# Rescheduling of the row-block transposes, the first loads and weight splits, and the memory-attention softmax loop in a hand-synchronised transformer layer

A Trainium2 kernel in raw Bass, reviewed for correctness before it was run.

## The reference

~~~python
import math
import jax, jax.numpy as jnp
from jax import lax
import numpy as np
D_MODEL = 1024
BATCH = 1
SEQ = 512
DEPTH = 1
MEM_LEN = 256
ATT_W = D_MODEL // 2
ATT_HD = 64
ATT_HEADS = ATT_W // ATT_HD
DILATED = ((128, 1), (512, 4), (2048, 16))
BLK = 128
ML_W = D_MODEL // 2
ML_HEADS = 4
ML_HD = ML_W // ML_HEADS
CHUNK = 128
CONV_K = 4
MIX_W = ATT_W + ML_W
SPLITS = [ATT_W, 2 * ATT_W, 3 * ATT_W, 3 * ATT_W + 2 * ML_W, 3 * ATT_W + 3 * ML_W, 3 * ATT_W + 4 * ML_W]
W_IN = 3 * ATT_W + 4 * ML_W + 2 * ML_HEADS
XA_HEADS = 4
XA_HD = D_MODEL // XA_HEADS
D_FF = ((8 * D_MODEL // 3 + 255) // 256) * 256
REL_BUCKETS = 32
REL_MAX_DIST = 2048
ALPHA = (2 * DEPTH) ** 0.25
BETA = (8 * DEPTH) ** -0.25
LN_EPS = 1e-5
NEG = -1e30
kernel_name = 'hymba_dilated_mlstm_macaron_deepnorm'
def layer_norm(x, g, b):
    xf = x.astype(jnp.float32)
    mu = jnp.mean(xf, -1, keepdims=True)
    var = jnp.mean(jnp.square(xf - mu), -1, keepdims=True)
    y = (xf - mu) * lax.rsqrt(var + LN_EPS)
    return (y * g.astype(jnp.float32) + b.astype(jnp.float32)).astype(x.dtype)
def swiglu(x, w_gate, w_up, w_down):
    return (jax.nn.silu(x @ w_gate) * (x @ w_up)) @ w_down
def t5_bucket(dist):
    exact = REL_BUCKETS // 2
    df = jnp.maximum(dist, 1).astype(jnp.float32)
    large = exact + (jnp.log(df / exact) / math.log(REL_MAX_DIST / exact) * (REL_BUCKETS - exact)).astype(jnp.int32)
    large = jnp.minimum(large, REL_BUCKETS - 1)
    return jnp.where(dist < exact, dist, large)
def band_offsets():
    qi = jnp.arange(BLK)[:, None]
    ki = jnp.arange(2 * BLK)[None, :]
    return qi + BLK - ki, ki
def branch_bias(rel_table, dilation, n_keys):
    off, _ = band_offsets()
    bucket = t5_bucket(dilation * jnp.clip(off, 0, n_keys))
    return jnp.transpose(rel_table.astype(jnp.float32)[bucket], (2, 0, 1))
def banded_attention(q, k, v, bias, n_keys):
    B, H, R, M, E = q.shape
    nb = M // BLK
    blocks = lambda t: t.reshape(B, H, R, nb, BLK, E)
    shift = lambda t: jnp.concatenate([jnp.zeros_like(t[:, :, :, :1]), t[:, :, :, :-1]], axis=3)
    qb, kb, vb = blocks(q), blocks(k), blocks(v)
    kk = jnp.concatenate([shift(kb), kb], axis=4)
    vv = jnp.concatenate([shift(vb), vb], axis=4)
    logits = jnp.einsum('bhrnqe,bhrnke->bhrnqk', qb, kk).astype(jnp.float32) * (ATT_HD ** -0.5)
    logits = logits + bias[:, None, None]
    off, ki = band_offsets()
    band = (off >= 0) & (off <= n_keys)
    valid = band[None] & ((jnp.arange(nb)[:, None, None] > 0) | (ki[None] >= BLK))
    logits = jnp.where(valid, logits, NEG)
    mx = jnp.max(logits, -1, keepdims=True)
    p = jnp.exp(logits - mx)
    s = jnp.sum(p, -1)
    o = jnp.einsum('bhrnqk,bhrnke->bhrnqe', p, vv) / s[..., None]
    lse = mx[..., 0] + jnp.log(s)
    return o.reshape(B, H, R, M, E), lse.reshape(B, H, R, M)
def dilated_branch(q, k, v, rel_table, window, dilation):
    B, H, S, E = q.shape
    span = dilation * BLK
    s_pad = -(-S // span) * span
    m_len = s_pad // dilation
    n_keys = window // dilation
    def fold(t):
        t = jnp.pad(t, ((0, 0), (0, 0), (0, s_pad - S), (0, 0)))
        return t.reshape(B, H, m_len, dilation, E).transpose(0, 1, 3, 2, 4)
    o, lse = banded_attention(fold(q), fold(k), fold(v), branch_bias(rel_table, dilation, n_keys), n_keys)
    o = o.transpose(0, 1, 3, 2, 4).reshape(B, H, s_pad, E)[:, :, :S]
    lse = lse.transpose(0, 1, 3, 2).reshape(B, H, s_pad)[:, :, :S]
    return o, lse
def dilated_attention(q, k, v, rel_table):
    outs, lses = [], []
    for window, dilation in DILATED:
        o, l = dilated_branch(q, k, v, rel_table, window, dilation)
        outs.append(o)
        lses.append(l)
    wts = jax.nn.softmax(jnp.stack(lses, 0), axis=0)
    return jnp.sum(wts[..., None] * jnp.stack(outs, 0), 0)
def causal_conv(x, w, b):
    S = x.shape[1]
    xp = jnp.pad(x, ((0, 0), (CONV_K - 1, 0), (0, 0)))
    y = b
    for j in range(CONV_K):
        y = y + xp[:, j:j + S] * w[j]
    return y
def mlstm(q, k, v, ig, fg):
    B, H, S, E = q.shape
    nc = S // CHUNK
    ch = lambda t: t.reshape(B, H, nc, CHUNK, E)
    q, k, v = ch(q), ch(k) * (E ** -0.5), ch(v)
    ig = ig.astype(jnp.float32).reshape(B, H, nc, CHUNK)
    logf = jax.nn.log_sigmoid(fg.astype(jnp.float32)).reshape(B, H, nc, CHUNK)
    b = jnp.cumsum(logf, -1)
    g = b[..., -1]
    a = g[..., None] - b + ig
    m_loc = jnp.max(a, -1)
    wa = jnp.exp(a - m_loc[..., None])
    c_loc = jnp.einsum('bhcl,bhcld,bhcle->bhcde', wa, v, k)
    n_loc = jnp.einsum('bhcl,bhcle->bhce', wa, k)
    def step(carry, inp):
        c, n, m = carry
        g_c, cl, nl, ml = inp
        m_new = jnp.maximum(g_c + m, ml)
        sp = jnp.exp(g_c + m - m_new)
        sl = jnp.exp(ml - m_new)
        c_new = sp[..., None, None] * c + sl[..., None, None] * cl
        n_new = sp[..., None] * n + sl[..., None] * nl
        return (c_new, n_new, m_new), (c, n, m)
    init = (jnp.zeros((B, H, E, E), jnp.float32), jnp.zeros((B, H, E), jnp.float32), jnp.zeros((B, H), jnp.float32))
    mv = lambda t: jnp.moveaxis(t, 2, 0)
    _, (c_prev, n_prev, m_prev) = lax.scan(step, init, (mv(g), mv(c_loc), mv(n_loc), mv(m_loc)))
    c_prev = jnp.moveaxis(c_prev, 0, 2)
    n_prev = jnp.moveaxis(n_prev, 0, 2)
    m_prev = jnp.moveaxis(m_prev, 0, 2)
    causal = jnp.tril(jnp.ones((CHUNK, CHUNK), bool))
    d_log = jnp.where(causal, b[..., :, None] - b[..., None, :] + ig[..., None, :], -jnp.inf)
    e_log = b + m_prev[..., None]
    m_t = jnp.maximum(e_log, jnp.max(d_log, -1))
    d_w = jnp.exp(d_log - m_t[..., None])
    e_w = jnp.exp(e_log - m_t)
    s_qk = jnp.einsum('bhcte,bhcse->bhcts', q, k) * d_w
    num = e_w[..., None] * jnp.einsum('bhcde,bhcte->bhctd', c_prev, q) + jnp.einsum('bhcts,bhcsd->bhctd', s_qk, v)
    den = e_w * jnp.einsum('bhce,bhcte->bhct', n_prev, q) + jnp.sum(s_qk, -1)
    h = num / jnp.maximum(jnp.abs(den), jnp.exp(-m_t))[..., None]
    return h.reshape(B, H, S, E)
def head_norm(h, g, n_heads):
    B, S, W = h.shape
    hf = h.astype(jnp.float32).reshape(B, S, n_heads, W // n_heads)
    mu = jnp.mean(hf, -1, keepdims=True)
    var = jnp.mean(jnp.square(hf - mu), -1, keepdims=True)
    y = ((hf - mu) * lax.rsqrt(var + LN_EPS)).reshape(B, S, W)
    return y * g.astype(jnp.float32)
def hybrid_mixer(x, w_in, conv_w, conv_b, ig_b, fg_b, ml_g, w_out, rel_table):
    B, S, _ = x.shape
    proj = x @ w_in
    qa, ka, va, qk_m, vm, om, gates = jnp.split(proj, SPLITS, axis=-1)
    heads = lambda t, h: t.reshape(B, S, h, -1).transpose(0, 2, 1, 3)
    att = dilated_attention(heads(qa, ATT_HEADS), heads(ka, ATT_HEADS), heads(va, ATT_HEADS), rel_table)
    att = att.transpose(0, 2, 1, 3).reshape(B, S, ATT_W).astype(x.dtype)
    qk_m = jax.nn.silu(causal_conv(qk_m, conv_w, conv_b))
    qm, km = jnp.split(qk_m, 2, axis=-1)
    ig = (gates[..., :ML_HEADS] + ig_b).transpose(0, 2, 1)
    fg = (gates[..., ML_HEADS:] + fg_b).transpose(0, 2, 1)
    h = mlstm(heads(qm, ML_HEADS), heads(km, ML_HEADS), heads(vm, ML_HEADS), ig, fg)
    h = h.transpose(0, 2, 1, 3).reshape(B, S, ML_W)
    h = jax.nn.sigmoid(om.astype(jnp.float32)) * h
    h = head_norm(h, ml_g, ML_HEADS).astype(x.dtype)
    return jnp.concatenate([att, h], axis=-1) @ w_out
def memory_attention(x, mem, wq, wkv, wo):
    B, S, _ = x.shape
    L = mem.shape[1]
    q = (x @ wq).reshape(B, S, XA_HEADS, XA_HD)
    kv = (mem @ wkv).reshape(B, L, 2, XA_HEADS, XA_HD)
    k, v = kv[:, :, 0], kv[:, :, 1]
    logits = jnp.einsum('bshe,bmhe->bhsm', q, k).astype(jnp.float32) * (XA_HD ** -0.5)
    p = jax.nn.softmax(logits, axis=-1)
    o = jnp.einsum('bhsm,bmhe->bshe', p, v).reshape(B, S, D_MODEL).astype(x.dtype)
    return o @ wo
def setup_inputs(seed: int = 0) -> dict:
    key = jax.random.key(seed)
    ks = jax.random.split(key, 20)
    f32 = jnp.float32
    nrm = lambda k, shape, scale: jax.random.normal(k, shape, f32) * scale
    return {
        'x': nrm(ks[0], (BATCH, SEQ, D_MODEL), 1.0),
        'mem': nrm(ks[1], (BATCH, MEM_LEN, D_MODEL), 1.0),
        'rel_bias': nrm(ks[2], (REL_BUCKETS, ATT_HEADS), 0.1),
        'ln_g': 1.0 + nrm(ks[3], (DEPTH, 4, D_MODEL), 0.02),
        'ln_b': nrm(ks[4], (DEPTH, 4, D_MODEL), 0.02),
        'ffn_w_gate': nrm(ks[5], (DEPTH, 2, D_MODEL, D_FF), D_MODEL ** -0.5),
        'ffn_w_up': nrm(ks[6], (DEPTH, 2, D_MODEL, D_FF), D_MODEL ** -0.5),
        'ffn_w_down': nrm(ks[7], (DEPTH, 2, D_FF, D_MODEL), BETA * D_FF ** -0.5),
        'w_in': nrm(ks[8], (DEPTH, D_MODEL, W_IN), D_MODEL ** -0.5),
        'conv_w': nrm(ks[9], (DEPTH, CONV_K, 2 * ML_W), CONV_K ** -0.5),
        'conv_b': nrm(ks[10], (DEPTH, 2 * ML_W), 0.02),
        'ig_bias': nrm(ks[11], (DEPTH, ML_HEADS), 0.1),
        'fg_bias': jnp.linspace(3.0, 6.0, ML_HEADS, dtype=f32)[None] + nrm(ks[12], (DEPTH, ML_HEADS), 0.1),
        'ml_norm_g': 1.0 + nrm(ks[13], (DEPTH, ML_W), 0.02),
        'w_out': nrm(ks[14], (DEPTH, MIX_W, D_MODEL), BETA * MIX_W ** -0.5),
        'xq_w': nrm(ks[15], (DEPTH, D_MODEL, D_MODEL), D_MODEL ** -0.5),
        'xkv_w': nrm(ks[16], (DEPTH, D_MODEL, 2 * D_MODEL), D_MODEL ** -0.5),
        'xo_w': nrm(ks[17], (DEPTH, D_MODEL, D_MODEL), BETA * D_MODEL ** -0.5),
    }
def reference(x, mem, rel_bias, ln_g, ln_b, ffn_w_gate, ffn_w_up, ffn_w_down, w_in, conv_w, conv_b,
              ig_bias, fg_bias, ml_norm_g, w_out, xq_w, xkv_w, xo_w):
    for l in range(DEPTH):
        x = layer_norm(ALPHA * x + 0.5 * swiglu(x, ffn_w_gate[l, 0], ffn_w_up[l, 0], ffn_w_down[l, 0]), ln_g[l, 0], ln_b[l, 0])
        x = layer_norm(ALPHA * x + hybrid_mixer(x, w_in[l], conv_w[l], conv_b[l], ig_bias[l], fg_bias[l],
                                                ml_norm_g[l], w_out[l], rel_bias), ln_g[l, 1], ln_b[l, 1])
        x = layer_norm(ALPHA * x + memory_attention(x, mem, xq_w[l], xkv_w[l], xo_w[l]), ln_g[l, 2], ln_b[l, 2])
        x = layer_norm(ALPHA * x + 0.5 * swiglu(x, ffn_w_gate[l, 1], ffn_w_up[l, 1], ffn_w_down[l, 1]), ln_g[l, 3], ln_b[l, 3])
    return x
_drawn_inputs = setup_inputs
def setup_inputs(seed=0):
    import zlib
    import numpy as np
    out = dict(_drawn_inputs(seed))
    spreads = {}
    factors = {'rel_bias': 8.0, 'conv_b': 8.0, 'ig_bias': 8.0, 'ml_norm_g': 8.0}
    for name, (base, spread) in spreads.items():
        noise = np.random.default_rng([zlib.crc32(name.encode()), seed]).standard_normal(out[name].shape)
        drawn = base * np.exp(spread * noise) if base else spread * noise
        out[name] = __import__('jax').numpy.asarray(drawn.astype(out[name].dtype))
    for name, factor in factors.items():
        out[name] = (out[name] * factor).astype(out[name].dtype)
    return out
~~~

## The kernel before

This version passed the check below.

Parts that the change does not touch are left out, as marked.

~~~python
import math
from contextlib import ExitStack
import concourse.bass as bass
from concourse import mybir
F32 = mybir.dt.float32
F32R = mybir.dt.float32r
ALU = mybir.AluOpType
ACT = mybir.ActivationFunctionType
AXX = mybir.AxisListType.X
P = 128
LN_EPS = 1e-5
ALPHA = 2 ** 0.25
RAW = 3
SPL = 6
AHEAD = 4
TAIL = 4
PTS = 5
def lin(const, per, i):
    return const if i is None else const + i * per
class Steps:
    def __init__(self, eng, sem):
        self.eng, self.sem, self.base, self.k = eng, sem, 0, 0
    def inc(self, ins):
        self.k += 1
        ins.then_inc(self.sem, 1)
    def link(self, ins):
        self.inc(ins)
        self.eng.wait_ge(self.sem, self.base + self.k)
# ... lines 29 to 34 left out
def macaron_layer(nc, x, mem, rel_bias, ln_g, ln_b, w_gate, w_up, w_down, w_in, conv_w, conv_b,
                  ig_bias, fg_bias, ml_g, w_out, xq_w, xkv_w, xo_w, onehot, lnm, bias_rows, out):
    S, D = x.shape[1], x.shape[2]
    FF = w_gate.shape[3]
    KT = D // P
    NB = S // P
    MB = mem.shape[1] // P
    FT = FF // P
    AH = rel_bias.shape[1]
    AW = D // 2
    HD = AW // AH
    PAIRS = AH // 2
    MH = ig_bias.shape[1]
    MW = D // 2
    XH = 4
    XSCALE = (D // XH) ** -0.5
    CK = conv_w.shape[1]
    DIST = onehot.shape[1]
    NA = AH * NB
    NX = XH * NB
    assert (S, D, MB, MW // MH, KT, HD, CK) == (512, 1024, 2, P, 8, 64, 4)
    assert FT % 3 == 1 and (FT - TAIL) % SPL == 0 and SPL == 2 * RAW
    U_VA = 3 * FT
    U_QK = U_VA + 4
    U_C0 = U_QK + 2 * PAIRS
    U_VM = U_C0 + 2
    U_C1 = U_VM + 4
    U_OM = U_C1 + 2
    U_C2 = U_OM + 4
    U_XK = U_C2 + 4
    U_WO = U_XK + KT
    U_XV = U_WO + KT
    U_XQ = U_XV + KT
    U_XO = U_XQ + KT
    U_F2 = U_XO + KT
    U_END = U_F2 + 3 * FT
    U_FFN = [0, U_F2]
    SPLIT_STEPS = [9, 10, 12, 13]
    DOWN = [(2 * FT, FT, 0), (U_WO, KT, FT), (U_XO, KT, FT + KT), (U_F2 + 2 * FT, FT, FT + 2 * KT)]
    U_CONV = [U_C0, U_C0 + 1, U_C1, U_C1 + 1, U_C2, U_C2 + 1, U_C2 + 2, U_C2 + 3]
    G_QK = NB
    G_C0 = G_QK + 2 * PAIRS
    G_VM = G_C0 + 2
    G_C1 = G_VM + NB
    G_OM = G_C1 + 2
    G_C2 = G_OM + NB
    G_CONV = [G_C0, G_C0 + 1, G_C1, G_C1 + 1, G_C2, G_C2 + 1, G_C2 + 2, G_C2 + 3]
    ctx = ExitStack()
    with ctx:
        KB = 1024
        start = -(-nc.sbuf_base // 64) * 64
        size = (nc.sbuf_usable_end - start) // 64 * 64 - 64
        ctx.enter_context(nc.sbuf_tensor("slab", [P, (size + start - nc.sbuf_base) // 4], F32))
# ... lines 88 to 143 left out
        XTF = [0, ar + 121 * KB // 2]
# ... lines 145 to 169 left out
        ps = [ctx.enter_context(nc.psum_tensor(f"ps{b}", [P, 512], F32)) for b in range(8)]
        def sem(name):
            return ctx.enter_context(nc.semaphore(name))
# ... lines 173 to 240 left out
        xk_ev = sem("xk_ev")
        xq_ev = sem("xq_ev")
        xl_ready = sem("xl_ready")
        xm_done = sem("xm_done")
        xe_done = sem("xe_done")
        xp_done = sem("xp_done")
        xt_done = sem("xt_done")
        xt_ev = sem("xt_ev")
# ... lines 249 to 253 left out
        def _(sp):
            def cols(w, c0, i=None, per=0):
                v = w.rearrange("(k p) c -> p k c", p=P)
                return v[:, :, c0:c0 + P] if i is None else v[:, :, bass.ds(c0 + i * per, P)]
            def load(c, src, i=None, rearr=True):
                if i is not None or c >= RAW:
                    sp.wait_ge(lo_done, lin(c - RAW + 1, SPL, i))
# ... lines 261 to 264 left out
            def ffn(n):
                u0 = U_FFN[n]
                def up_tile(j, i=None):
                    load(u0 + 2 * j, cols(w_gate[0, n], j * P, i, 3 * P), i)
                    load(u0 + 2 * j + 1, cols(w_up[0, n], j * P, i, 3 * P), i)
                for j in range(0 if u0 else 2, 3):
                    up_tile(j)
# ... lines 272 to 274 left out
                up_tile(FT - 1)
                d0 = u0 + 2 * FT
                with sp.Fori(0, (FT - TAIL) // SPL) as i:
                    for j in range(SPL):
                        load(d0 + j, w_down[0, n, bass.ds(j * P + i * (SPL * P), P), :], i)
                for k in range(FT - TAIL, FT):
                    load(d0 + k, w_down[0, n, k * P:(k + 1) * P, :])
            def load_x(b):
                sp.dma_start(xn[:, b, :], x[0, b * P:(b + 1) * P, :]).then_inc(x_in[b], 16)
            load_x(0)
            load(0, cols(w_gate[0, 0], 0))
            load_x(1)
            load(1, cols(w_up[0, 0], 0))
            load(2, cols(w_gate[0, 0], P))
            load_x(2)
            load_x(3)
            load(3, cols(w_up[0, 0], P))
            ffn(0)
            def rows4(u, c0):
                v = w_in[0, :, c0:c0 + 512].rearrange("(k p) c -> p k c", p=P)
                for t in range(4):
                    load(u + t, v[:, 2 * t:2 * t + 2, :])
            def conv_pair(h):
                load(U_CONV[2 * h], cols(w_in[0], 3 * AW + h * P))
                load(U_CONV[2 * h + 1], cols(w_in[0], 3 * AW + MW + h * P))
            rows4(U_VA, 2 * AW)
            for p in range(PAIRS):
                load(U_QK + 2 * p, cols(w_in[0], p * P))
                load(U_QK + 2 * p + 1, cols(w_in[0], AW + p * P))
            conv_pair(0)
            rows4(U_VM, 3 * AW + 2 * MW)
            conv_pair(1)
# ... lines 307 to 309 left out
            for t in range(KT):
                load(U_XK + t, cols(xkv_w[0], t * P))
            for k in range(KT):
                load(U_WO + k, w_out[0, k * P:(k + 1) * P, :])
            for k in range(KT):
                load(U_XV + k, xkv_w[0, k * P:(k + 1) * P, D:2 * D])
            for t in range(KT):
                load(U_XQ + t, cols(xq_w[0], t * P))
            for k in range(KT):
                load(U_XO + k, xo_w[0, k * P:(k + 1) * P, :])
            ffn(1)
            for b in range(NB):
# ... lines 322 to 373 left out
        def _(pe):
# ... lines 375 to 377 left out
            def three(dst, lh, ll, rh, rl, start, stop):
                mm(dst, lh, rh, start=start, stop=False)
                mm(dst, lh, rl, start=False, stop=False)
                return mm(dst, ll, rh, start=False, stop=stop)
            def cols_part(u, dst, xh, xl, k0, k1, rows=slice(None), used=True):
                s = u % SPL
                for k in range(k0, k1):
                    last = three(dst, whi[s][:, k * P:(k + 1) * P], wlo[s][:, k * P:(k + 1) * P],
                                 xh[:, k, rows], xl[:, k, rows], k == 0, k == KT - 1)
                if k1 == KT and used:
                    last.then_inc(unit_used, 1)
            def transpose_rows(n, b):
# ... lines 390 to 397 left out
            def ffn_up(n):
                u0, xh, xl = U_FFN[n], xth[3 * n], xtl[3 * n]
                def tile(f, i=None):
                    bank = 2 * (f % 3)
                    if i is not None or n or f >= 3:
                        pe.wait_ge(h_done, lin(FT * n + f - 2, 3, i))
                    need(u0 + 2 * f, i)
                    cols_part(u0 + 2 * f, ps[bank][:, :], xh, xl, 0, KT)
                    need(u0 + 2 * f + 1, i)
                    cols_part(u0 + 2 * f + 1, ps[bank + 1][:, :], xh, xl, 0, KT)
                for half in range(2):
                    pe.wait_ge(xlo_done, NB * 3 * n + 2 * half + 2)
                    rows = slice(half * 256, half * 256 + 256)
                    for u in range(4):
                        if half == 0:
                            need(u0 + u)
                        cols_part(u0 + u, ps[u][:, rows], xh, xl, 0, KT, rows, half == 1)
                        if n == 0 and half == 0 and u >= 2:
                            transpose_rows(0, u)
                        elif n and half == 0 and u == 2:
                            transpose_rows(3, 3)
                tile(2)
                if n == 0:
                    bias_rows_and_conv_columns()
                with pe.Fori(1, FT // 3) as i:
                    for f in range(3):
                        tile(f, i)
                tile(FT - 1)
            def product(n, k, b, start, stop, halves=(0, 1)):
                u0, nk, h0 = DOWN[n]
                u, s = u0 + k, (h0 + k) % SPL
                for half in halves:
                    c = slice(half * 512, half * 512 + 512)
                    last = three(ps[2 * b + half][:, :], hhi[s][:, b * P:(b + 1) * P],
                                 hlo[s][:, b * P:(b + 1) * P], whi[u % SPL][:, c], wlo[u % SPL][:, c],
                                 start, stop)
                return last
            def need_both(n, k, i=None):
                need(DOWN[n][0] + k, i)
                pe.wait_ge(hlo_done, lin(DOWN[n][2] + k + 1, SPL, i))
            def open_block(n, b, k0=0, k1=TAIL, used=False):
                for k in range(k0, k1):
                    if b == 3:
# ... lines 441 to 444 left out
            def down(n, order, first):
                nk = DOWN[n][1]
                def k_tile(k, i=None):
                    need_both(n, k, i)
                    opening = k == 0 and i is None
                    for b in order:
                        if opening:
# ... lines 452 to 460 left out
                else:
                    for b in order:
                        first(b)
                        open_block(n, b, used=b == order[-1])
                for b in range(NB):
                    for half in range(2):
                        end = b == NB - 1 and half == 1
                        for k in range(nk - TAIL, nk):
                            if b == 0 and half == 0:
                                need_both(n, k)
                            last = product(n, k, b, False, k == nk - 1, (half,))
                            if end:
                                last.then_inc(unit_used, 1)
                        if not end:
                            last.then_inc(acc_done, 1)
                    if n < 3 and b >= 1:
                        transpose_rows(n + 1, b - 1)
            def rows_block(u0, b, dst, xh, xl):
                for t in range(4):
                    if b == 0:
                        need(u0 + t)
                    s = (u0 + t) % SPL
                    for kk in range(2):
                        k = 2 * t + kk
                        last = three(dst, xh[:, k, b * P:(b + 1) * P], xl[:, k, b * P:(b + 1) * P],
                                     whi[s][:, kk * 512:(kk + 1) * 512], wlo[s][:, kk * 512:(kk + 1) * 512],
                                     k == 0, k == KT - 1)
                    if b == NB - 1:
                        last.then_inc(unit_used, 1)
                if b < NB - 1:
                    last.then_inc(grp_done, 1)
            def bias_rows_and_conv_columns():
                pe.wait_ge(small_in, 16 * 9)
                mm(ps[6][0:AH, :], relb[:, :], oh_sb[:, 0:512], start=True, stop=True)
                mm(ps[7][0:AH, 0:DIST - 512], relb[:, :], oh_sb[:, 512:DIST], start=True, stop=True)
                nc.tensor.transpose(ps[7][:, 256:256 + CK * KT + KT], crow[:, :],
                                    ident[0:CK * KT + KT, 0:CK * KT + KT]).then_inc(brow_ready, 1)
            pe.wait_ge(pool_ok, 2)
            transpose_rows(0, 0)
            transpose_rows(0, 1)
            ffn_up(0)
            down(0, (3, 1, 2, 0), lambda b: pe.wait_ge(*{3: (brow_done, 1), 1: (h_done, FT - 2), 2: (h_done, FT - 1),
                                                         0: (h_done, FT)}[b]))
            xh, xl = xth[1], xtl[1]
            for b in range(NB):
                if b == 2:
                    transpose_rows(1, 3)
                pe.wait_ge(xlo_done, NB + b + 1)
                rows_block(U_VA, b, ps[2 * b][:, :], xh, xl)
            pe.wait_ge(wg_done, 1)
            for b in range(NB):
                for k in range(KT):
                    last = three(ps[1][:, b * 2 * MH:(b + 1) * 2 * MH], xh[:, k, b * P:(b + 1) * P],
                                 xl[:, k, b * P:(b + 1) * P], wg_hi[:, k, :], wg_lo[:, k, :], k == 0, k == KT - 1)
            last.then_inc(gate_mm, 1)
            def project(u, g, k0=0, k1=KT):
                if k0 == 0:
                    need(u)
                    pe.wait_ge(pj_ev, g if g == G_QK else g - 1)
                cols_part(u, ps[6 + g % 2][:, :], xh, xl, k0, k1)
            project(U_QK, G_QK)
            pe.wait_ge(gate_ev, 1)
# ... lines 523 to 534 left out
            def logits(n):
# ... lines 536 to 542 left out
                mm(ps[n % 2][:, 0:(i + 1) * P], qk[(2 * p) % 4][rows, i * P:(i + 1) * P],
                   qk[(2 * p + 1) % 4][rows, 0:(i + 1) * P], start=True, stop=True).then_inc(lg_ready, 1)
            def transpose_p(n):
                pe.wait_ge(p_done, n + 1)
                if n >= 2:
                    pe.wait_ge(pt_done, n - 1)
                if n >= 11 and n % 8 == 3:
                    pe.wait_ge(mt_ev, (n - 11) // 8 + 1)
                for j in range(n % NB + 1):
# ... lines 552 to 605 left out
            def kq(h, j):
# ... lines 607 to 613 left out
                mm(ps[j % 2][:, 0:S - j * P], qk[(2 * h + 1) % 4][:, j * P:(j + 1) * P],
                   qk[(2 * h) % 4][:, j * P:S], start=True, stop=True).then_inc(kq_done, 1)
            def numerators(h):
                pe.wait_ge(st_done, NB * (h + 1))
# ... lines 618 to 630 left out
            def spread_g(h):
                if h == 0:
                    pe.wait_ge(pt_done, NA)
                else:
                    pe.wait_ge(e_done, NB * h)
                mm(ps[2][:, :], sel[:, h, :], grow[:, :], start=True, stop=True).then_inc(gb_ready, 1)
            def transpose_mem(b):
                if b == 0:
# ... lines 639 to 646 left out
            def mem_key(t):
                if t == 0:
                    pe.wait_ge(mlo_done, MB)
                elif t >= 2:
                    pe.wait_ge(xk_ev, t - 1)
                need(U_XK + t)
                cols_part(U_XK + t, ps[6 + t % 2][:, 0:MB * P], mth, mtl, 0, KT)
            for h in range(MH):
                spread_g(h)
                kq(h, 0)
                kq(h, 1)
                if h == 0:
                    project(U_C1, G_C1)
                elif h == 1:
                    project(U_C2, G_C2)
                elif h == 2:
                    project(U_C2 + 3, G_C2 + 3)
                else:
# ... lines 665 to 668 left out
                if h == 0:
                    project(U_C1 + 1, G_C1 + 1)
                    rows_group(U_OM, G_OM, 0)
                elif h == 1:
                    project(U_C2 + 1, G_C2 + 1)
                elif h == 2:
                    transpose_mem(0)
                else:
                    mem_key(3)
                numerators(h)
                if h == 0:
                    for b in range(1, NB):
                        rows_group(U_OM, G_OM, b)
                elif h == 1:
                    project(U_C2 + 2, G_C2 + 2)
                elif h == 2:
                    transpose_mem(1)
            mem_key(4)
            for h in range(MH - 1):
                mem_key(5 + h)
                transpose_o(PAIRS + h)
            def first(b):
                if b == 3:
                    pe.wait_ge(xk_ev, KT)
                elif b == 0:
                    pe.wait_ge(st_done, NB * MH)
                elif b == 2:
                    transpose_o(KT - 1)
                    pe.wait_ge(fin1_done, MH)
                else:
                    pe.wait_ge(mt_ev, KT)
            down(1, (3, 0, 2, 1), first)
            pe.wait_ge(xlo_done, NB * 2 + 2)
            for k in range(KT):
                if k == 3:
                    transpose_rows(2, 3)
                u = U_XV + k
                need(u)
                for b in range(MB):
                    for half in range(2):
                        c = slice(half * 512, half * 512 + 512)
                        last = three(ps[2 * b + half][:, :], mth[:, k, b * P:(b + 1) * P],
                                     mtl[:, k, b * P:(b + 1) * P], whi[u % SPL][:, c], wlo[u % SPL][:, c],
                                     k == 0, k == KT - 1)
                last.then_inc(unit_used, 1)
            def query(t, k0=0, k1=KT):
                if k0 == 0:
                    if t >= 2:
                        pe.wait_ge(xq_ev, t - 1)
                    need(U_XQ + t)
                cols_part(U_XQ + t, ps[6 + t % 2][:, :], xth[2], xtl[2], k0, k1)
            pe.wait_ge(xlo_done, NB * 3)
            query(0)
            query(1)
            for n in range(NX + 4):
                if 2 <= n < NX + 2:
                    m = n - 2
                    pe.wait_ge(xp_done, m + 1)
                    if m >= 2:
                        pe.wait_ge(xt_ev, m - 1)
                    for b in range(MB):
                        last = nc.tensor.transpose(ps[2 + m % 2][:, b * P:(b + 1) * P],
                                                   xp[m % 3][:, b * P:(b + 1) * P], ident[:, :])
                    last.then_inc(xt_done, 1)
                if n < NX - NB and n % NB == 0:
                    query(2 + n // 2, 0, 4)
                elif n == NX - NB:
                    pe.wait_ge(xq_ev, KT)
                    open_block(2, 3, 0, 1)
                if n < NX:
                    h, i = divmod(n, NB)
                    if i == 0:
                        pe.wait_ge(xq_ev, 2 * h + 2)
                    if n == 0:
                        pe.wait_ge(xv_ev, 2 * MB)
                    if n >= 2:
                        pe.wait_ge(xe_done, n - 1)
                    for c in range(2):
                        last = mm(ps[n % 2][:, 0:MB * P], qx[(2 * h + c) % 4][:, i * P:(i + 1) * P],
                                  km[:, 2 * h + c, :], start=c == 0, stop=c == 1)
                    last.then_inc(xl_ready, 1)
                if n >= 6 and (n - 6) % NB < 2:
                    h, c = divmod(n - 6, NB)
                    if c == 0:
                        pe.wait_ge(xt_ev, NB * (h + 1))
                    if h:
                        pe.wait_ge(mt_ev, KT + 2 * h - 1 + c)
                    for b in range(MB):
                        last = mm(ps[4 + c][:, :], vmem[:, b, (2 * h + c) * P:(2 * h + c + 1) * P],
                                  xpt[h % 2][:, b, :], start=b == 0, stop=b == MB - 1)
                    last.then_inc(xo_ready, 1)
                if n < NX - NB:
                    if n % NB:
                        query(2 + n // 2, 4 * (n % 2), 4 * (n % 2) + 4)
                elif n > NX - NB and n < NX:
                    open_block(2, 3, n - NX + NB, n - NX + NB + 1)
                elif n == NX:
                    pe.wait_ge(xe_done, NX)
                    open_block(2, 0, 0, 2)
                elif n == NX + 1:
                    open_block(2, 0, 2, 4)
            down(2, (1, 2), lambda b: pe.wait_ge(*{1: (xt_ev, NX), 2: (mt_ev, 2 * KT)}[b]))
            ffn_up(1)
            down(3, (3, 1, 2, 0), lambda b: pe.wait_ge(h_done, {3: 1, 1: 2 * FT - 2, 2: 2 * FT - 1, 0: 2 * FT}[b]))
        @block.scalar
        def _(act):
            step = Steps(act, a_step)
            def fn(*a, **k):
                return nc.scalar.activation(*a, **k)
            def split(c, i=None):
# ... lines 779 to 794 left out
            def inv_std(n, b):
                act.wait_ge(var_done, NB * n + b + 1)
                step.link(fn(rstd[:, b:b + 1], mv[:, b, 1:2], ACT.Ln, bias=eps_col[:, 0:1]))
                fn(rstd[:, b:b + 1], rstd[:, b:b + 1], ACT.Exp, scale=-0.5).then_inc(rstd_done, 1)
            def h_tile(n, k, i=None):
# ... lines 800 to 854 left out
                if n < 3:
                    x_hi(n + 1, 0)
                inv_std(n, 2)
                if n < 3:
                    x_hi(n + 1, 1)
                split(ut + AHEAD + 2)
                split(ut + AHEAD + 3)
                inv_std(n, 3)
                if n < 3:
                    x_hi(n + 1, 2)
            x_hi(0, 0)
            split(0)
            x_hi(0, 1)
            split(1)
            split(2)
            x_hi(0, 2)
            split(3)
            x_hi(0, 3)
            ffn_up(0)
            ffn_down(0)
            def evacuate(g, dst, ready, value, func=ACT.Copy, scale=1.0, bank=None):
                act.wait_ge(ready, value)
                src = ps[6 + g % 2 if bank is None else bank][:, :]
                if len(dst.shape) == 3:
                    src = src.rearrange("p (h c) -> p h c", h=dst.shape[1])
                fn(dst, src, func, scale=scale).then_inc(pj_ev, 1)
            def va_block(b):
                ready = (grp_done, b + 1) if b < 3 else (unit_used, U_VA + 4)
                evacuate(b, va[:, b, :], *ready, bank=2 * b)
            split(U_VA + 4)
            va_block(0)
            split(U_VA + 5)
# ... lines 887 to 906 left out
            act.wait_ge(fabs_done, 1)
            step.link(fn(r_e[:, :], r_e[:, :], ACT.Exp, scale=-1.0))
            fn(r_e[:, :], r_e[:, :], ACT.Ln, bias=1.0).then_inc(flog_done, 1)
            split(U_QK + 5)
# ... lines 911 to 917 left out
            def probs(n):
                w = (n % NB + 1) * P
                act.wait_ge(nmax_done, n + 1)
                fn(lg[n % 3][:, 0:w], lg[n % 3][:, 0:w], ACT.Exp, bias=nmax[:, n:n + 1],
                   accum_out=rsum[:, n:n + 1]).then_inc(p_done, 1)
            def p_copy(n):
                w = (n % NB + 1) * P
# ... lines 925 to 987 left out
            def key_tile(t):
                act.wait_ge(unit_used, U_XK + t + 1)
                fn(km[:, t, :], ps[6 + t % 2][:, 0:MB * P], ACT.Copy).then_inc(xk_ev, 1)
            weights(0, 0)
            weights(0, 1)
# ... lines 993 to 1040 left out
                split(U_XK + t + AHEAD)
                key_tile(t)
            split_mt(1, 0)
            split_mt(1, 1)
            for h in range(MH - 1):
                split(U_XK + 5 + h + AHEAD)
                key_tile(5 + h)
                mt_copy(PAIRS + h)
                if h < 2:
                    split_mt(1, 2 + h)
            head_std(MH - 1, MH)
            mt_copy(KT - 1)
            mt_down(1)
            for k in range(KT):
                split(U_XV + k + AHEAD)
                if k == 3:
                    x_hi(2, 3)
            act.wait_ge(unit_used, U_XV + KT)
            for b in range(MB):
                for h in range(2):
                    fn(vmem[:, b, h * 512:(h + 1) * 512], ps[2 * b + h][:, :], ACT.Copy).then_inc(xv_ev, 1)
            def query(t):
                act.wait_ge(unit_used, U_XQ + t + 1)
                fn(qx[t % 4][:, :], ps[6 + t % 2][:, :], ACT.Copy, scale=XSCALE).then_inc(xq_ev, 1)
            split(U_XQ + AHEAD)
            query(0)
            split(U_XQ + 1 + AHEAD)
            query(1)
            for n in range(NX + 5):
                if n % 2 == 0 and 2 <= n <= 12:
                    query(1 + n // 2)
                if 2 <= n < NX + 2:
                    h, i = divmod(n - 2, NB)
                    act.wait_ge(xt_done, n - 1)
                    if h >= 2:
                        act.wait_ge(xo_ready, 2 * (h - 1))
                    fn(xpt[h % 2][:, :, i * P:(i + 1) * P],
                       ps[2 + n % 2][:, 0:MB * P].rearrange("p (b c) -> p b c", b=MB), ACT.Copy).then_inc(xt_ev, 1)
                if n < NX:
                    act.wait_ge(xm_done, n + 1)
                    if n >= 3:
                        act.wait_ge(xt_done, n - 2)
                    fn(xp[n % 3][:, :], ps[n % 2][:, 0:MB * P], ACT.Exp, bias=nmax[:, n:n + 1],
                       accum_out=rsum[:, n:n + 1]).then_inc(xe_done, 1)
                if n % 2 == 1 and n < 12:
                    split(U_XQ + 2 + n // 2 + AHEAD)
                if n >= 7 and (n - 7) % NB < 2:
                    h, c = divmod(n - 7, NB)
                    t = 2 * h + c
# ... lines 1090 to 1098 left out
        def _(dve):
# ... lines 1100 to 1119 left out
            def norm(n, b):
# ... lines 1121 to 1136 left out
                if n < 3:
                    v.scalar_tensor_tensor(out=xn[:, b, :], in0=xn[:, b, :], scalar=rstd[:, b:b + 1],
                                           in1=gb[:, 1, :], op0=ALU.mult, op1=ALU.add).then_inc(ln_done, 1)
                else:
                    for h in range(2):
                        c = slice(h * 512, h * 512 + 512)
                        v.scalar_tensor_tensor(out=xn[:, b, c], in0=xn[:, b, c], scalar=rstd[:, b:b + 1],
                                               in1=gb[:, 1, c], op0=ALU.mult, op1=ALU.add).then_inc(out_ready, 1)
            def split_h(n, k, i=None):
                src = hb[n][:, k * S:(k + 1) * S] if i is None else hb[n][:, bass.ds(k * S + i * (SPL * S), S)]
# ... lines 1147 to 1149 left out
            def ffn_up(n):
                u0 = U_FFN[n]
                def tile(f, i=None):
# ... lines 1153 to 1160 left out
                    v.scalar_tensor_tensor(out=dst, in0=e[:, :], scalar=0.25, in1=ps[bank + 1][:, :],
                                           op0=ALU.mult, op1=ALU.mult).then_inc(h_done, 1)
                for f in range(3):
                    tile(f)
# ... lines 1165 to 1197 left out
            def tail(n):
# ... lines 1199 to 1204 left out
                    x_lo(n + 1, 0)
                norm(n, 2)
                if n < 3:
                    x_lo(n + 1, 1)
                split(ut + AHEAD + 2)
                split(ut + AHEAD + 3)
                norm(n, 3)
                if n < 3:
                    x_lo(n + 1, 2)
            step.link(v.memset(eps_col[:, :], LN_EPS))
            x_lo(0, 0)
            split(0)
            x_lo(0, 1)
            split(1)
            split(2)
            x_lo(0, 2)
            split(3)
            x_lo(0, 3)
            ffn_up(0)
            ffn_down(0)
            split(U_VA + 4)
            split(U_VA + 5)
            x_lo(1, 3)
            split(U_VA + 6)
            split(U_VA + 7)
            for s in range(2):
                step.link(v.memset(craw[s][:, 0:CK - 1], 0.0))
            step.link(v.memset(r_one[:, :], 1.0))
            split(U_QK + 4)
            dve.wait_ge(grow_ready, 1)
            step.link(v.tensor_scalar(r_ig[:, :], ps[3][0:MH, :], gbias[:, 0:1], None, ALU.add))
            step.link(v.tensor_scalar(r_f[:, :], ps[5][0:MH, :], gbias[:, 1:2], None, ALU.add))
            v.scalar_tensor_tensor(out=r_e[:, :], in0=r_f[:, :], scalar=-1.0, in1=r_f[:, :],
                                   op0=ALU.mult, op1=ALU.max).then_inc(fabs_done, 1)
            dve.wait_ge(flog_done, 1)
            step.link(v.scalar_tensor_tensor(out=r_f[:, :], in0=r_f[:, :], scalar=0.0, in1=r_e[:, :],
                                             op0=ALU.min, op1=ALU.subtract))
            step.link(v.tensor_tensor_scan(r_sum[:, :], r_one[:, :], r_f[:, :], 0.0, ALU.mult, ALU.add))
            step.link(v.tensor_tensor(r_a[:, :], r_ig[:, :], r_sum[:, :], ALU.subtract))
            step.link(v.tensor_tensor_scan(grow[:, :], r_a[:, :], r_a[:, :], 0.0, ALU.max, ALU.max))
            v.scalar_tensor_tensor(out=r_f[:, :], in0=r_sum[:, :], scalar=-1.0, in1=grow[:, :],
                                   op0=ALU.mult, op1=ALU.subtract).then_inc(rows_done, 1)
            split(U_QK + 5)
            def logits(n):
# ... lines 1249 to 1255 left out
                v.scalar_tensor_tensor(out=lg[n % 3][:, 0:w], in0=ps[n % 2][:, 0:w], scalar=HD ** -0.5,
                                       in1=wb[h % 2][:, S - w:S], op0=ALU.mult, op1=ALU.add).then_inc(lg_done, 1)
                dve.wait_ge(lg_done, n + 1)
                v.tensor_reduce(nmax[:, n:n + 1], lg[n % 3][:, 0:w], AXX, ALU.max, negate=True).then_inc(nmax_done, 1)
            def divide(n):
                h, i = divmod(n, NB)
                p = h // 2
                dve.wait_ge(pv_done, n + 1)
                if n % 8 == 0 and p >= 2:
                    dve.wait_ge(ot_done, p - 1)
                step.link(v.reciprocal(rinv[:, n:n + 1], rsum[:, n:n + 1]))
                v.tensor_scalar(ob[p % 2][:, i, (h % 2) * HD:(h % 2 + 1) * HD], ps[4 + n % 2][:, 0:HD],
                                rinv[:, n:n + 1], None, ALU.mult).then_inc(o_done, 1)
            def conv(t):
                c = t // 2 + MH * (t % 2)
                y, r = cy[t % 2], craw[t % 2]
                dve.wait_ge(pj_ev, G_CONV[t] + 1)
                step.link(v.tensor_scalar(y[:, :], r[:, 0:S], ccol[:, c:c + 1],
                                          ccol[:, CK * KT + c:CK * KT + c + 1], ALU.mult, ALU.add))
                for j in range(1, CK):
# ... lines 1276 to 1280 left out
            def silu(t):
# ... lines 1282 to 1285 left out
                v.scalar_tensor_tensor(out=qk[t % 4][:, :], in0=e, scalar=1.0, in1=y[:, :],
                                       op0=ALU.add, op1=ALU.mult).then_inc(conv_out, 1)
            for n in range(NA):
                logits(n)
# ... lines 1290 to 1309 left out
            def sigmoid_om(b):
                dve.wait_ge(pj_ev, G_OM + b + 1)
                v.tensor_scalar(om[:, b, :], om[:, b, :], 1.0, 0.5, ALU.add, ALU.mult).then_inc(om_done, 1)
            def weigh(h, j):
                s = NB * h + j
# ... lines 1315 to 1321 left out
                v.scalar_tensor_tensor(out=pt[(NA + s) % PTS][:, 0:w], in0=ps[j % 2][:, 0:w], scalar=float(P) ** -0.5 / 4,
                                       in1=ew[j % 2][:, 0:w], op0=ALU.mult, op1=ALU.mult).then_inc(st_done, 1)
            def gated(h):
                dve.wait_ge(mpv_done, h + 1)
# ... lines 1326 to 1359 left out
            def head_norm(h):
# ... lines 1361 to 1367 left out
                gain = mlg[:, h * P:(h + 1) * P].unsqueeze(1).to_broadcast([P, NB, P])
                v.tensor_tensor(o[:, :, :], o[:, :, :], gain, ALU.mult).then_inc(hn_done, 1)
            def mem_lo(b):
                for h in range(2):
# ... lines 1372 to 1425 left out
            for h in range(MH - 1):
                head_norm(h)
                if h < 2:
                    split(U_XK + 3 + h + AHEAD)
            gated(MH - 1)
            split_mt(1, 0)
            split_mt(1, 1)
            for h in range(MH - 1):
                split(U_XK + 5 + h + AHEAD)
                if h < 2:
                    split_mt(1, 2 + h)
            head_norm(MH - 1)
            mt_down(1)
            for k in range(KT):
                split(U_XV + k + AHEAD)
                if k == 3:
                    x_lo(2, 3)
            split(U_XQ + AHEAD)
            split(U_XQ + 1 + AHEAD)
            for n in range(NX + 1):
                if n < NX:
                    dve.wait_ge(xl_ready, n + 1)
                    v.tensor_reduce(nmax[:, n:n + 1], ps[n % 2][:, 0:MB * P], AXX, ALU.max, negate=True)\
                        .then_inc(xm_done, 1)
                if n >= 1:
                    m = n - 1
                    dve.wait_ge(xe_done, m + 1)
                    step.link(v.reciprocal(rinv[:, m:m + 1], rsum[:, m:m + 1]))
                    v.tensor_scalar(xp[m % 3][:, :], xp[m % 3][:, :], rinv[:, m:m + 1], None, ALU.mult)\
                        .then_inc(xp_done, 1)
                if n % 2 == 1 and n < 12:
                    split(U_XQ + 2 + n // 2 + AHEAD)
                if n in SPLIT_STEPS:
                    split_mt(2, SPLIT_STEPS.index(n))
            mt_down(2)
            x_lo(3, 3)
            ffn_up(1)
            ffn_down(1)
def key_distance_tables(seq, buckets, max_dist, heads):
    import numpy as np
    d = seq - 1 - np.arange(seq + P)
    exact = buckets // 2
    df = np.maximum(d, 1).astype(np.float32)
    large = exact + (np.log(df / np.float32(exact)) / np.float32(math.log(max_dist / exact))
                     * np.float32(buckets - exact)).astype(np.int32)
# ... lines 1471 to 1477 left out
_INS = ['x', 'mem', 'rel_bias', 'ln_g', 'ln_b', 'ffn_w_gate', 'ffn_w_up', 'ffn_w_down', 'w_in', 'conv_w', 'conv_b',
        'ig_bias', 'fg_bias', 'ml_norm_g', 'w_out', 'xq_w', 'xkv_w', 'xo_w']
def kernel(**inputs):
# ... lines 1481 to 1488 left out
    for name, a in named:
        arrays[f"in_{name}"] = a
        args.append(nc.dram_tensor(f"in_{name}", a.shape, mybir.dt.from_np(a.dtype), kind="ExternalInput").ap())
    args.append(nc.dram_tensor("bias_rows", (lnm.shape[0], P, lnm.shape[1]), F32).ap())
    args.append(nc.dram_tensor("out", inputs['x'].shape, F32, kind="ExternalOutput").ap())
# ... lines 1494 to 1497 left out
~~~

## The change

The change shortens the waits of the tensor engine at phase boundaries. The transposes of normalised row block 2 move out of the tail of each down product into the start of the next phase, so that useful products run while layer norm finishes. The fourth weight tile is loaded and split before the last rows of x are needed. In memory attention, the division of the previous tile comes before the row maximum at each head boundary, and the first early output product follows the logits of that step.

~~~diff
--- before.py
+++ after.py
@@ -286,10 +286,10 @@
             load_x(1)
             load(1, cols(w_up[0, 0], 0))
             load(2, cols(w_gate[0, 0], P))
             load_x(2)
+            load(3, cols(w_up[0, 0], P))
             load_x(3)
-            load(3, cols(w_up[0, 0], P))
             ffn(0)
             def rows4(u, c0):
                 v = w_in[0, :, c0:c0 + 512].rearrange("(k p) c -> p k c", p=P)
                 for t in range(4):
@@ -411,12 +411,10 @@
                     for u in range(4):
                         if half == 0:
                             need(u0 + u)
                         cols_part(u0 + u, ps[u][:, rows], xh, xl, 0, KT, rows, half == 1)
-                        if n == 0 and half == 0 and u >= 2:
-                            transpose_rows(0, u)
-                        elif n and half == 0 and u == 2:
-                            transpose_rows(3, 3)
+                        if half == 0 and u in (1, 2):
+                            transpose_rows(3 * n, u + 1)
                 tile(2)
                 if n == 0:
                     bias_rows_and_conv_columns()
                 with pe.Fori(1, FT // 3) as i:
@@ -472,9 +470,9 @@
                             if end:
                                 last.then_inc(unit_used, 1)
                         if not end:
                             last.then_inc(acc_done, 1)
-                    if n < 3 and b >= 1:
+                    if n < 3 and b in (1, 2):
                         transpose_rows(n + 1, b - 1)
             def rows_block(u0, b, dst, xh, xl):
                 for t in range(4):
                     if b == 0:
@@ -502,10 +500,10 @@
             down(0, (3, 1, 2, 0), lambda b: pe.wait_ge(*{3: (brow_done, 1), 1: (h_done, FT - 2), 2: (h_done, FT - 1),
                                                          0: (h_done, FT)}[b]))
             xh, xl = xth[1], xtl[1]
             for b in range(NB):
-                if b == 2:
-                    transpose_rows(1, 3)
+                if b in (1, 2):
+                    transpose_rows(1, b + 1)
                 pe.wait_ge(xlo_done, NB + b + 1)
                 rows_block(U_VA, b, ps[2 * b][:, :], xh, xl)
             pe.wait_ge(wg_done, 1)
             for b in range(NB):
@@ -699,10 +697,10 @@
                     pe.wait_ge(mt_ev, KT)
             down(1, (3, 0, 2, 1), first)
             pe.wait_ge(xlo_done, NB * 2 + 2)
             for k in range(KT):
-                if k == 3:
-                    transpose_rows(2, 3)
+                if k in (2, 4):
+                    transpose_rows(2, 1 + k // 2)
                 u = U_XV + k
                 need(u)
                 for b in range(MB):
                     for half in range(2):
@@ -731,11 +729,8 @@
                                                    xp[m % 3][:, b * P:(b + 1) * P], ident[:, :])
                     last.then_inc(xt_done, 1)
                 if n < NX - NB and n % NB == 0:
                     query(2 + n // 2, 0, 4)
-                elif n == NX - NB:
-                    pe.wait_ge(xq_ev, KT)
-                    open_block(2, 3, 0, 1)
                 if n < NX:
                     h, i = divmod(n, NB)
                     if i == 0:
                         pe.wait_ge(xq_ev, 2 * h + 2)
@@ -759,9 +754,11 @@
                     last.then_inc(xo_ready, 1)
                 if n < NX - NB:
                     if n % NB:
                         query(2 + n // 2, 4 * (n % 2), 4 * (n % 2) + 4)
-                elif n > NX - NB and n < NX:
+                elif n < NX:
+                    if n == NX - NB:
+                        pe.wait_ge(xq_ev, KT)
                     open_block(2, 3, n - NX + NB, n - NX + NB + 1)
                 elif n == NX:
                     pe.wait_ge(xe_done, NX)
                     open_block(2, 0, 0, 2)
@@ -866,10 +863,10 @@
             split(0)
             x_hi(0, 1)
             split(1)
             split(2)
+            split(3)
             x_hi(0, 2)
-            split(3)
             x_hi(0, 3)
             ffn_up(0)
             ffn_down(0)
             def evacuate(g, dst, ready, value, func=ACT.Copy, scale=1.0, bank=None):
@@ -1052,9 +1049,9 @@
             mt_copy(KT - 1)
             mt_down(1)
             for k in range(KT):
                 split(U_XV + k + AHEAD)
-                if k == 3:
+                if k == 4:
                     x_hi(2, 3)
             act.wait_ge(unit_used, U_XV + KT)
             for b in range(MB):
                 for h in range(2):
@@ -1216,10 +1213,10 @@
             split(0)
             x_lo(0, 1)
             split(1)
             split(2)
+            split(3)
             x_lo(0, 2)
-            split(3)
             x_lo(0, 3)
             ffn_up(0)
             ffn_down(0)
             split(U_VA + 4)
@@ -1437,23 +1434,28 @@
             head_norm(MH - 1)
             mt_down(1)
             for k in range(KT):
                 split(U_XV + k + AHEAD)
-                if k == 3:
+                if k == 4:
                     x_lo(2, 3)
             split(U_XQ + AHEAD)
             split(U_XQ + 1 + AHEAD)
+            def row_max(n):
+                dve.wait_ge(xl_ready, n + 1)
+                v.tensor_reduce(nmax[:, n:n + 1], ps[n % 2][:, 0:MB * P], AXX, ALU.max, negate=True)\
+                    .then_inc(xm_done, 1)
+            def divide_x(n):
+                dve.wait_ge(xe_done, n + 1)
+                step.link(v.reciprocal(rinv[:, n:n + 1], rsum[:, n:n + 1]))
+                v.tensor_scalar(xp[n % 3][:, :], xp[n % 3][:, :], rinv[:, n:n + 1], None, ALU.mult)\
+                    .then_inc(xp_done, 1)
             for n in range(NX + 1):
-                if n < NX:
-                    dve.wait_ge(xl_ready, n + 1)
-                    v.tensor_reduce(nmax[:, n:n + 1], ps[n % 2][:, 0:MB * P], AXX, ALU.max, negate=True)\
-                        .then_inc(xm_done, 1)
+                if n % NB and n < NX:
+                    row_max(n)
                 if n >= 1:
-                    m = n - 1
-                    dve.wait_ge(xe_done, m + 1)
-                    step.link(v.reciprocal(rinv[:, m:m + 1], rsum[:, m:m + 1]))
-                    v.tensor_scalar(xp[m % 3][:, :], xp[m % 3][:, :], rinv[:, m:m + 1], None, ALU.mult)\
-                        .then_inc(xp_done, 1)
+                    divide_x(n - 1)
+                if n % NB == 0 and n < NX:
+                    row_max(n)
                 if n % 2 == 1 and n < 12:
                     split(U_XQ + 2 + n // 2 + AHEAD)
                 if n in SPLIT_STEPS:
                     split_mt(2, SPLIT_STEPS.index(n))
~~~

## The check

The check is the build for the chip, then a run in the instruction-level simulator with its race detector on. The run must end, and the outputs must be finite and agree with the reference within bounds. The ways it can end:

A. it passes
B. a data race: two accesses to the same memory (SBUF, PSUM or DRAM) that nothing orders, a PSUM bank conflict among them
C. a semaphore race: a wait that different increments can meet, or an increment or clear that is not ordered with a wait and can change what the wait sees
D. deadlock or hang: instructions wait on each other for ever, whether the build finds the cycle, the simulator stops, or the run times out
E. NaN or inf turns up in an output or on the way
F. wrong values: finite, but they differ from the reference by more than the check allows
G. a read of memory that was never written or still holds another tile's data, or an access out of bounds
H. the build refuses the kernel: no space, an operand or instruction that the hardware rules do not allow, or a check of the builder such as low-precision accumulation
I. the chip stops the program with an error

## The review, before the run

The arithmetic is unchanged; only order moves. The risks are therefore a cross-engine cycle, a PSUM bank reused too early, or a counter that now advances in another order. `transpose_rows` is not shown. Its neighbours imply that block b goes to banks 2b and 2b+1 and waits for `ln_done`, or for `x_in[b]` when n is 0.

**Transpose coverage.** Each set still emits blocks 0, 1, 2, 3 in order, once each.
- Set 0: two before `ffn_up(0)`, then `transpose_rows(3 * n, u + 1)` at u = 1, 2 gives blocks 2 and 3.
- Set 1: `b in (1, 2)` in `down(0)` gives 0 and 1; the VA loop gives `b + 1` = 2, 3.
- Set 2: `1 + k // 2` at k = 2, 4 gives 2, 3.
- Set 3: `ffn_up(1)` gives 2, 3.

Counters in block order stay valid.

**Cycle after `down(0)`.** ACT and DVE now sit in `x_hi(1,2)`/`x_lo(1,2)` until PE has finished `rows_block` 0. That block needs `xlo_done` 5 and units U_VA to U_VA+3. The tail splits `ut + AHEAD + 2` and `+ 3`, which are U_VA+2 and U_VA+3, before block 2 of x. Their slots are freed by `unit_used` in the b = 3 products, which wait for nothing later. PE then transposes block 2. Block 3 needs only `norm(0,3)`, which DVE runs before `x_lo(1,2)`. No cycle.

**Cycle after `down(1)`.** PE k = 0, 1 need U_XV and U_XV+1, split before `x_hi(2,2)`. At k = 2 PE releases `x_hi(2,2)`. ACT and DVE reach `k == 4` after splitting U_XV+8, whose slot is U_XV+2's, used at PE k = 2. PE k = 3 needs U_XV+3, already split, and k = 4 transposes block 3 before `need(U_XV+4)`. No cycle.

**Cycle after `down(2)`.** `ffn_up(1)` waits for `xlo_done` 14. All four units U_F2 to U_F2+3 are split before `x_hi(3,2)`. The second half waits for 16. Closed.

**Banks.** Units 0 to 3 and the XV products use banks 0-3; late transposes use 4-7. `rows_block` 2 and 3 write `ps[4]` and `ps[6]` behind `xlo_done` 7 and 8. `tile(2)` uses banks 4 and 5 after `xlo_done` 4 or 16. Queries in banks 6 and 7 follow `xlo_done` 12. The old sums in 4-7 were read before `ln_done`.

**xn and xth.** The next write of an xn block is in a later norm, behind PE increments that follow the transpose. The x_hi writes of sets 1 to 3 come no earlier than before, so they cannot hit an earlier tenant; set 0 has none.

**Start.** `load(3)` waits for `lo_done` 1, which is split(0). That needs only x block 0 and weight tile 0, so `load_x(3)` behind it cannot block its own condition. ACT and DVE swap `split(3)` and `x_hi/x_lo(0,2)` alike; PE transposes block 2 after units 0 and 1.

**Softmax loop.** `row_max` still runs 0..15 and `divide_x` 0..15, so `xm_done` and `xp_done` keep their meanings. At n = 4, 8, 12, `divide_x(n-1)` waits for exp(n-1). That exp needs `row_max(n-1)` from the previous trip and `xt_done` n-2. The latter comes from PE trip n-1 after `divide_x(n-3)`. Neither needs `row_max(n)`. Reuse of `ps[n % 2]` is still guarded by `xe_done` n-1 and of `xp[n % 3]` by `xt_done`.

**Open block.** `elif n < NX` covers n = 12..15 and gives k = 0..3 once each. `pe.wait_ge(xq_ev, KT)` still precedes the first write of banks 6 and 7. Unit U_XO is split at n = 5 and `split_mt(2, 0)` runs at n = 9 on DVE. Moving it after logits(12) removes a wait from the path to `row_max(12)`.

**Numerics and build.** Same operands, shapes and accumulation flags; no new storage.

**Least trusted place.** The U_VA boundary deserves the least trust, because ACT and DVE now block on a transpose behind a full `rows_block`, and some of the ACT code there is not shown. The visible order closes it.

Chances: A 91%, B 3%, C 1%, D 3%, E 0.5%, F 0.5%, G 0.5%, H 0.3%, I 0.2%.

Forecast: A

## The result

The version passed the check.

## Which parts matter

Each of these was run through the same check:

- the change without its part at lines 703 to 737 (from `if k == 3:`) of the kernel before: deadlocked ("DeadlockException: Deadlock detected! / simulate(): machine quiescent with 19 timeline(s) still parked — deadlock: /   core 0 I-3625: parked on SemWait { wait: SyncWait { sync_type: semaphore, id: 133, ant_name: Some("xlo_done"), wait_mode: sem_ge_imm, wait_value: Some(12), wait_reg: None }, receive_overhead_ns: 12 }")
- the change without its part at lines 1441 to 1455 (from `if k == 3:`) of the kernel before: passed the check

## Why

The change moves transposes of row blocks, so the first condition is that every block is still transposed once, in order. For set 2 the pieces are `if n < 3 and b in (1, 2):` in `down(1)`, giving blocks 0 and 1, and `transpose_rows(2, 1 + k // 2)` at k = 2 and 4, giving blocks 2 and 3.

The run without the part at lines 703 to 737 breaks this. It keeps `if k == 3:` with `transpose_rows(2, 3)` while `down(1)` no longer emits block 2, so set 2 gets three transposes for four blocks.

In code order the waiter is `pe.wait_ge(xlo_done, NB * 3)`, after the XV loop and before `query(0)`. It is the only visible wait for 12. To get there PE passed `need(U_XV + 7)`. DVE splits that unit at its k = 3, after `x_lo(2, 2)`. So `x_lo(2, 2)` got through although block 2 was never transposed. The likely reading is a shared counter that block 3's transposes advanced. `x_lo(2, 3)`, after the k = 4 split, would then be the missing twelfth increment: PE waits for it, and the transpose it needs does not exist. The bodies of `x_lo`, `transpose_rows` and `need` are left out, so the counter is an inference.

That run would also have issued `open_block(2, 3, 0, 1)` twice at n = 12, but PE stopped before it.

**XV loop.** When DVE and ACT stand at block 2 in the tail, splits reach U_XV+3. PE issues block 2 at k = 2, after needing only U_XV and U_XV+1. Block 3 comes at the top of k = 4, before `need(U_XV + 4)`, and DVE has split U_XV+4 before `x_lo(2, 3)`. Issuing both late blocks only after `need(U_XV + 4)` would close a cycle through U_XV+4 (not run).

**VA boundary.** Block 0 of the products needs `xlo_done` 5 and four units split before block 2 is awaited. `transpose_rows(1, b + 1)` precedes the wait for `NB + b + 1`, so block 2 is issued a trip ahead of its own wait for 7. On DVE `x_lo(1, 3)` stands before `split(U_VA + 6)`. That split reuses the slot of U_VA, which is released only in block 3's products, behind `xlo_done` 8. Swapping those two DVE lines would hang (not run).

**First loads.** `load(3, ...)` waits for `lo_done` 1, which is `split(0)`. That follows `x_lo(0, 0)` and needs x block 0 and unit 0, both issued earlier. `load_x(3)` behind it blocks nothing that its wait needs.

**Softmax loop.** At n = 4, 8 and 12 `divide_x(n - 1)` goes first. Its exp needs `row_max(n - 1)` from the previous trip, and nothing in that chain needs `row_max(n)`. The run without the part at lines 1441 to 1455 keeps the old DVE order and DVE's `if k == 3:`, and passes. So that reordering and the move of `x_lo(2, 3)` to k = 4 are not needed for correctness; they are a matter of schedule.

**Early output product.** With `elif n < NX:`, trips 12 to 15 open k = 0 to 3 once each, and `pe.wait_ge(xq_ev, KT)` still stands before the first.

The evidence does not settle the banks, the waits inside `transpose_rows`, or where ACT runs `x_hi(1, 3)`: those lines are left out, and only the passing runs speak for them. No run shows whether the new order is faster.

## On a chip

The page "PSUM — Partial Sum Buffer" of the Trainium skill says that two engines in one bank and quadrant at once raise an error on trn2 and can return wrong data. The late transposes into PSUM and the engines that read them therefore rely on their semaphores at the chip's own timing, for which only the simulator's race detector has vouched. No chip run and no timing is shown, so the intended saving is open too.

## The review in hindsight

The forecast was right. The step that decided it was the count under "Transpose coverage", which held each set to blocks 0 to 3 once each and for set 2 spelt out the late half: "`1 + k // 2` at k = 2, 4 gives 2, 3." The run that kept the old XV loop lacked block 2 of that set and deadlocked, so the check was aimed at the place that matters.

The cycle analysis after `down(1)` also holds. Units up to U_XV+3 are split before block 2 is awaited, and U_XV+8 reuses the slot of U_XV+2, six units back. The softmax argument stands as well; the chain for exp(n-1) does reach back to `divide_x(n-3)`, through the copy's wait in the same ACT trip.

The bank argument rests on an assumption about `transpose_rows`, and the review says so openly ("is not shown"). No real flaw shows. The review named the VA boundary as least trusted; no run with a part left out tested it.

## What to carry to other kernels

When work moves from the end of one phase to the start of the next, count the items over both loops together: the moved index must leave one place and appear in the other exactly once. The run that kept one half of such a move lost one transpose and deadlocked at a later wait for the full count. In a hand-synchronised kernel, a wait can get past a missing item and the hang appear further on, so trace back from the parked wait to the increments that should have fed it.
